# A change to a kernel

A Trainium2 kernel in raw Bass. Each change is traced through the code before it is run; then its result is given, and at the end why.

## The inputs

From the reference program:

~~~python
D_MODEL = 1024
BATCH = 1
SEQ = 512
DEPTH = 2
GRID_W = 64
N_MIXERS = 2
NA_HEADS = 16
NA_HEAD_DIM = D_MODEL // NA_HEADS
NA_KH = 8
NA_KW = 16
DA_HEADS = 8
DA_HEAD_DIM = D_MODEL // (2 * DA_HEADS)
Q_BLOCK = 128
T5_BUCKETS = 32
T5_MAX_DIST = 128
D_FF = 2816
CONV_WIDTH = 3
PLE_DIM = 256
N_NORMS = 5
N_A_LAYERS = (DEPTH + 1) // 2
N_B_LAYERS = DEPTH // 2
EPS = 1e-6
DEPTH_2 = 1
CHUNK = 64
HEAD_DIM = 64
N_MIX_HEADS = D_MODEL // HEAD_DIM
MLA_HEADS = N_MIX_HEADS // 4
RWKV_HEADS = (N_MIX_HEADS - MLA_HEADS) // 2
GDN_HEADS = N_MIX_HEADS - MLA_HEADS - RWKV_HEADS
RWKV_WIDTH = RWKV_HEADS * HEAD_DIM
MLA_WIDTH = MLA_HEADS * HEAD_DIM
GDN_WIDTH = GDN_HEADS * HEAD_DIM
MIX_WIDTH = RWKV_WIDTH + MLA_WIDTH + GDN_WIDTH
RWKV_DECAY_LORA = 64
RWKV_ICLR_LORA = 64
RWKV_GATE_LORA = 128
RWKV_GN_EPS = 64e-5
MLA_NOPE_DIM = 64
MLA_ROPE_DIM = 32
MLA_QK_DIM = MLA_NOPE_DIM + MLA_ROPE_DIM
MLA_V_DIM = HEAD_DIM
MLA_Q_LORA = 256
MLA_KV_LORA = 128
ROPE_BASE = 10000.0
def setup_inputs(seed=0):
    out = dict(first_inputs(seed))
    for name, value in second_inputs(seed + 1).items():
        if name != "x":
            out[name + "_2"] = value
    return out
def setup_inputs(seed=0):
    import zlib
    import numpy as np
    out = dict(_drawn_inputs(seed))
    spreads = {}
    factors = {'t5_table': 3.665,
     'ffn_conv_b': 3.503,
     'rwkv_w2_2': 8.0,
     'rwkv_a0_2': 8.0,
     'rwkv_k_k_2': 2.976,
     'rwkv_k_a_2': 2.774,
     'rwkv_gn_g_2': 8.0,
     'rwkv_gn_b_2': 53.357,
     'mla_q_norm_g_2': 8.0,
     'mla_w_uq_2': 2.777,
     'mla_kv_norm_g_2': 8.0,
     'mla_q_qk_g_2': 8.0,
     'mla_k_qk_g_2': 8.0,
     'gdn_o_norm_g_2': 7.171,
     'ln_ffn_g_2': 4.636,
     'rwkv_r_k_2': 2.807}
    for name, (base, spread) in spreads.items():
        noise = np.random.default_rng([zlib.crc32(name.encode()), seed]).standard_normal(out[name].shape)
        drawn = base * np.exp(spread * noise) if base else spread * noise
        out[name] = jnp.asarray(drawn.astype(out[name].dtype))
    for name, factor in factors.items():
        out[name] = (out[name] * factor).astype(out[name].dtype)
    return out
~~~

## The kernel

This version passes the check below. Parts that the changes do not touch are left out, as marked.

~~~python
import math
from contextlib import ExitStack
import numpy as np
import concourse.bass as bass
from concourse import mybir
F32 = mybir.dt.float32
F32R = mybir.dt.float32r
I32 = mybir.dt.int32
ALU = mybir.AluOpType
ACT = mybir.ActivationFunctionType
AX = mybir.AxisListType
LN_EXP = "natural_log_exp_and_others"
P = 128
S = 512
TT = S // P
D = 1024
# ... lines 17 to 20 left out
NB = GRID_W // QC
# ... lines 22 to 32 left out
CHUNK = 64
NCH = S // CHUNK
MIX_T = 3
MLA_HEADS, MLA_QK, MLA_NOPE, MLA_ROPE = 4, 96, 64, 32
GN_EPS = 64e-5
IN_T = 27
# ... lines 39 to 45 left out
PARAMS = {}
# ... lines 47 to 68 left out
def constants():
# ... lines 70 to 103 left out
    rot = np.zeros((P, 32), np.float32)
# ... lines 105 to 127 left out
        self.sb = lambda name, shape, dt=F32: ctx.enter_context(nc.sbuf_tensor(name, shape, dt))
        self.X = self.sb("X", [P, DT, S])
# ... lines 130 to 138 left out
    def c(self, name, rows=slice(0, P)):
        at, n = CONSTS[name]
        return self.const[rows, at:at + n]
    def p(self, name, j=0, rows=slice(0, P)):
        return self.par[rows, PARAMS[name] + j:PARAMS[name] + j + 1]
# ... lines 144 to 157 left out
class Stage:
# ... lines 159 to 174 left out
    def sb(self, name, shape, dt=F32):
        return self.ctx.enter_context(self.k.nc.sbuf_tensor(f"{self.name}_{name}", shape, dt))
    def ps(self, name, shape):
        return self.ctx.enter_context(self.k.nc.psum_tensor(f"{self.name}_{name}", shape, F32))
class Splitter:
    def __init__(self, k, st, rhs_tiles, rhs_slots=None):
# ... lines 181 to 212 left out
    def link(ins):
        ins.then_inc(sem, 1)
        count[0] += 1
        eng.wait_ge(sem, count[0])
# ... lines 217 to 222 left out
            def _(sp):
                sp.dma_start(k.X[:, :, :], k.dram["xT"].rearrange("(t p) s -> p t s", p=P)).then_inc(loaded, 16)
                for g in range(RING):
                    sp.dma_start(k.ring[:, g, :], k.dram["weights"][g, :, :]).then_inc(k.ring_full[g], 16)
            @block.scalar
            def _(act):
                act.dma_start(k.par[:, :], k.dram["params"]).then_inc(loaded, 16)
                act.dma_start(k.const[:, :], k.dram["consts"]).then_inc(loaded, 16)
                act.wait_ge(loaded, 48)
class Front:
    def __init__(self, k, st, splitter, rhs=None, pre=None, post=None, post_summed=False):
# ... lines 234 to 371 left out
            def _(sp):
                k.refill(sp, n_tiles)
# ... lines 374 to 394 left out
            def _(dve):
                if ev.begin:
                    ev.begin(dve)
                dve.sem_inc(bank_free, 4)
                front.vector(dve)
                two_ahead(dve, n_tiles, lambda turn, c: sp_.split_chunk(dve, turn, c),
                          ev.vector and (lambda turn, j: ev.vector(dve, turn, j)), front.vector_rstd)
            @block.scalar
            def _(act):
                front.scalar(act)
                two_ahead(act, n_tiles, lambda turn, c: sp_.round_chunk(act, turn, c),
                          ev.scalar and (lambda turn, j: ev.scalar(act, turn, j)), front.scalar_rstd)
            if ev.gpsimd or front.gpsimd:
                @block.gpsimd
                def _(pool):
                    if front.gpsimd:
                        front.gpsimd(pool)
                    if ev.gpsimd:
                        ev.gpsimd(pool)
# ... lines 414 to 422 left out
            def _(sp):
                k.refill(sp, n_blocks)
# ... lines 425 to 448 left out
            def _(dve):
                def split(turn, c):
                    sp_.split_rhs(dve, rhs[:, turn * RING + c, :], c % 2, turn * RING + (c + 1))
                    sp_.split_chunk(dve, turn, c)
                split(0, 0)
                split(0, 1)
                two_ahead(dve, n_blocks, split)
                for o in range(0, DT, 2 if dst is not None else 1):
                    wait_tile(dve, o)
                    if dst is not None:
                        dve.tensor_copy(dst[:, o, :], acc[:, o, :])
                    else:
                        dve.tensor_tensor(k.X[:, o, :], k.X[:, o, :], acc[:, o, :], ALU.add)
            @block.scalar
            def _(act):
                def split(turn, c):
                    if c >= 2:
                        act.wait_ge(k.chunk_done, turn * RING + (g0 + c - 1))
                    sp_.round_rhs(act, rhs[:, turn * RING + c, :], c % 2)
                    sp_.round_chunk(act, turn, c)
                split(0, 0)
                split(0, 1)
                two_ahead(act, n_blocks, split)
                if dst is not None:
                    for o in range(1, DT, 2):
                        wait_tile(act, o)
                        act.activation(dst[:, o, :], acc[:, o, :], ACT.Copy)
        k.g += n_blocks
def scaled_out(k, dst, scales=None):
    def evacuation(st, acc, tile_done, bank_free):
        def vector(dve, turn, j):
            tile_done(dve, turn, j)
            scale = 1.0 if scales is None else k.par[:, bass.ds(turn * 4 + (j + PARAMS[scales]), 1)]
# ... lines 482 to 551 left out
def neighborhood(k, qkv, out):
    KEYS = GRID_H * KC
    with Stage(k, "na") as st:
        vt = st.sb("vt", [P, NB, 2, D])
# ... lines 556 to 558 left out
        bias = st.sb("bias", [P, 2, NB, KEYS])
        e = st.sb("e", [P, 2, NB, KEYS])
        et = st.sb("et", [P, 2, 2 * NB, P])
        nmax = st.sb("nmax", [P, 2, NB])
        tot = st.sb("tot", [P, 2, NB])
        inv = st.sb("inv", [P, 2, NB])
        o = st.sb("o", [P, 2, NB, P])
        s_ps = st.ps("s_ps", [P, 2, NB, KEYS])
        t_ps = st.ps("t_ps", [P, 2 * NB, P])
# ... lines 568 to 579 left out
        with k.nc.Block() as block:
            @block.sync
            def _(sp):
                for h in range(NA_HEADS):
                    if h >= 2:
                        sp.wait_ge(bias_done, h - 1)
                    sp.dma_start(rel[:, h % 2, :], k.dram["window_bias"][h, :, :]).then_inc(rel_loaded[h % 2], 16)
# ... lines 587 to 655 left out
            def _(act):
# ... lines 657 to 662 left out
                for h in range(NA_HEADS + 1):
# ... lines 664 to 669 left out
                    if h < NA_HEADS:
                        act.wait_ge(maxed, h + 1)
                        for b in range(NB):
                            act.activation(e[:, h % 2, b, :], e[:, h % 2, b, :], ACT.Exp, bias=nmax[:, h % 2, b:b + 1],
                                           accum_out=tot[:, h % 2, b:b + 1]).then_inc(exped, 1)
# ... lines 675 to 715 left out
def differential(k, qkv, out):
    W = 896
    NBLK = DA_HEADS * TT
    with Stage(k, "da") as st:
        vt = st.sb("vt", [P, TT, D])
# ... lines 721 to 733 left out
        nmax = st.sb("nmax", [P, 2, 2])
        tot = st.sb("tot", [P, 2, 2])
        inv = st.sb("inv", [P, 2, 2])
        sq = st.sb("sq", [P, 2, S])
        ms = st.sb("ms", [P, DA_HEADS // 2, S])
        s_ps = st.ps("s_ps", [P, 2, 2, S])
        t_ps = st.ps("t_ps", [P, TT, P])
# ... lines 741 to 750 left out
        with k.nc.Block() as block:
            @block.sync
            def _(sp):
                sp.dma_start(table[:, :], k.dram["t5_table"]).then_inc(loaded, 16)
                sp.dma_start(lam[:, :, :], bass.AP(k.dram["da_lambda"].tensor, 0, [[0, P], [1, 256]])).then_inc(loaded, 16)
                sp.wait_ge(t5_out, 2)
                sp.dma_start(scr, t5[:, :]).then_inc(stored, 16)
                sp.wait_ge(stored, 16)
                for h in range(DA_HEADS):
                    if h >= 2:
                        sp.wait_ge(flip_ps, 2 * (h - 1))
                    sp.dma_start(raw[:, h % 2, :], bass.AP(scr.tensor, h * 1024, [[1, P], [1, W]])).then_inc(
                        rel_loaded[h % 2], 16)
# ... lines 764 to 875 left out
            def _(act):
# ... lines 877 to 910 left out
                for n in range(NBLK + 3):
# ... lines 912 to 926 left out
                    if n < NBLK:
                        act.wait_ge(maxed, n + 1)
                        for m in range(2):
                            act.activation(e[:, n % 2, m, :], e[:, n % 2, m, :], ACT.Exp, bias=nmax[:, n % 2, m:m + 1],
                                           accum_out=tot[:, n % 2, m:m + 1]).then_inc(exped, 1)
# ... lines 932 to 954 left out
            def _(sp):
                sp.dma_start(pt[:, :, :], k.dram["pT"][layer].rearrange("(t p) s -> p t s", p=P)).then_inc(loaded, 16)
                k.refill(sp, DT + 2)
# ... lines 958 to 1004 left out
            def _(act):
                front.scalar(act)
                for f in range(DT):
                    sp_.round_chunk(act, 0, f + 2)
                    if f == 0:
                        front.scalar_rstd(act)
                        act.wait_ge(loaded, 16)
                        for b in range(PLE_T):
                            sp_.round_rhs(act, pt[:, b, :], DT + b)
                    act.wait_ge(scaled, f + 1)
                    act.activation(gate[:, f, :], pre[:, f % 2, :], ACT.Sigmoid).then_inc(gated, 1)
            @block.gpsimd
            def _(pool):
                front.gpsimd(pool)
                for f in range(DT):
                    pool.wait_ge(prod_done, f + 1)
                    pool.tensor_tensor(k.X[:, f, :], k.X[:, f, :], prod[:, f % 2, :], ALU.add).then_inc(added, 1)
# ... lines 1022 to 1037 left out
G_Q, G_K, G_V, G_GATE, MISC = 14, 17, 20, 23, 26
ROOT_E = math.exp(-0.5)
def rwkv_features(k, pi, kr, bi, ki, pc):
    with Stage(k, "rw") as st:
# ... lines 1042 to 1053 left out
        ld, cw, ew, en, sq = (st.sb(n, [P, 2, S]) for n in ("ld", "cw", "ew", "en", "sq"))
# ... lines 1055 to 1061 left out
        with k.nc.Block() as block:
            @block.sync
            def _(sp):
                sp.dma_start(lora[:, :, :], k.dram["lora"]).then_inc(loaded, 16)
            @block.tensor
            def _(pe):
                pe.wait_ge(loaded, 16)
                pe.wait_ge(tw_done, 1)
                pe.wait_ge(sg_done, 1)
                for i in range(MIX_T):
                    col = slice(i * P, i * P + P)
                    if i >= 1:
                        pe.wait_ge(gates, 3 * i)
                    pe.matmul(lw_ps[:, :], lora[0:64, 0, col], tw[0:64, :], start=True, stop=True).then_inc(lora_done, 1)
                    pe.matmul(la_ps[:, :], lora[64:128, 1, col], z(R_WA, slice(64, 128)), start=True, stop=True).then_inc(lora_done, 1)
                    pe.matmul(lg_ps[:, :], lora[:, 2, col], sg[:, :], start=True, stop=True).then_inc(lora_done, 1)
                    pe.wait_ge(squared, i + 1)
                    pe.matmul(ss_ps[:, :], k.c("heads"), sq[:, i % 2, :], start=True, stop=True).then_inc(ss_done, 1)
                    pe.wait_ge(rk_done, i + 1)
                    pe.matmul(bs_ps[:, :], k.c("heads"), cw[:, i % 2, :], start=True, stop=True).then_inc(bs_done, 1)
# ... lines 1082 to 1110 left out
            def _(dve):
# ... lines 1112 to 1119 left out
                for i in range(MIX_T):
# ... lines 1121 to 1143 left out
                    dve.tensor_tensor(pi[:, R_K + i, :], bs_ps[:, :], z(R_V + i), ALU.mult).then_inc(tile_done, 1)
                dve.wait_ge(tile_done, MIX_T)
def delta_features(k, pi, kb, qd, rows, cols, el):
    with Stage(k, "gd") as st:
# ... lines 1148 to 1153 left out
        sq = st.sb("sq", [P, 2, S])
# ... lines 1155 to 1161 left out
        with k.nc.Block() as block:
            @block.scalar
            def _(act):
                for t in range(9):
                    act.activation(cv(t), pi[:, G_Q + t, :], ACT.Copy, scale=k.p("gc3", t)).then_inc(c0, 1)
                act.activation(rows[hr, 1, :], pi[32:38, MISC, :], ACT.Sigmoid).then_inc(beta_done, 1)
                act.activation(ea[hr, 0:1], k.p("a_log", 0, hr), ACT.Exp).then_inc(beta_done, 1)
                act.wait_ge(x_done, 2)
                act.activation(sp_[hr, :], ax[hr, :], ACT.Exp).then_inc(e_done, 1)
                act.wait_ge(e_done, 1)
                act.activation(sp_[hr, :], sp_[hr, :], ACT.Ln, bias=1.0).then_inc(l_done, 1)
                act.wait_ge(gl_done, 1)
                act.activation(rows[hr, 2, :], rows[hr, 0, :], ACT.Exp).then_inc(rows_done, 1)
                act.activation(rows[hr, 3, :], gl[hr, :], ACT.Exp).then_inc(rows_done, 1)
                for t in range(9):
                    act.wait_ge(conv_done, 3 * t + 3)
                    act.activation(pi[:, G_Q + t, :], cv(t), ACT.Silu).then_inc(silued, 1)
                for n in range(6):
# ... lines 1180 to 1183 left out
                    act.activation(sq[:, n % 2, :], pi[:, G_Q + n, :], ACT.Square).then_inc(squared, 1)
                    act.wait_ge(ss_done, n + 1)
                    act.activation(sq[:, n % 2, :], ss_ps[:, :], ACT.Ln, bias=k.eps[:, 0:1]).then_inc(ln_done, 1)
                    act.wait_ge(ln_done, n + 1)
                    act.activation(sq[:, n % 2, :], sq[:, n % 2, :], ACT.Exp, scale=-0.5).then_inc(rn_done, 1)
            @block.tensor
            def _(pe):
# ... lines 1191 to 1199 left out
                for n in range(6):
# ... lines 1201 to 1203 left out
                    pe.matmul(ss_ps[:, :], k.c("heads"), sq[:, n % 2, :], start=True, stop=True).then_inc(ss_done, 1)
# ... lines 1205 to 1211 left out
            def _(dve):
                link = linker(dve, chain)
                dve.tensor_scalar(x[hr, :], pi[hr, MISC, :], k.p("dt", 0, hr), None, ALU.add).then_inc(x_done, 1)
# ... lines 1215 to 1222 left out
                dve.tensor_tensor_scan(rows[hr, 0, :], k.c("restart", hr), sp_[hr, :], 0.0, ALU.mult, ALU.add).then_inc(gc_done, 1)
# ... lines 1224 to 1227 left out
                for t in range(9):
                    dve.wait_ge(c0, t + 1)
                    for n, lag in enumerate((1, 2, 3)):
                        dve.scalar_tensor_tensor(out=cv(t, slice(lag, S)), in0=pi[:, G_Q + t, 0:S - lag], scalar=k.p(f"gc{3 - lag}", t),
                                                 in1=cv(t, slice(lag, S)), op0=ALU.mult, op1=ALU.add).then_inc(conv_done, 1)
# ... lines 1233 to 1236 left out
                for n in range(6):
# ... lines 1238 to 1242 left out
                    else:
                        dve.tensor_tensor(pi[:, G_Q + n, :], pi[:, G_Q + n, :], sq[:, n % 2, :], ALU.mult).then_inc(normed, 1)
# ... lines 1245 to 1253 left out
def chunk_operators(k, name, b, kr, ki, v, rd, scratch, mt, n0, qt, y0, delta=None, pc=None):
    U8 = 2 * TT
    with Stage(k, name) as st:
# ... lines 1257 to 1266 left out
        ps = st.ps("ps", [P, 8, S])
# ... lines 1268 to 1284 left out
        with k.nc.Block() as block:
            @block.tensor
            def _(pe):
                for i in range(MIX_T):
                    previous_pair(pe, i)
                    srcs = [b[:, i, :], v[:, i, :]] + ([] if delta else [ki[:, i, :]])
                    for n, src in enumerate(srcs):
                        for t in range(TT):
                            mm = pe.transpose(units(n)[:, t, :], src[:, t * P:t * P + P], k.c("ident"))
                        mm.then_inc(s["turned"], 1)
                    if not delta:
                        for t in range(TT):
                            mm = pe.transpose(units(3)[:, t, :], kr[:, i, t, 0, :], k.c("ident"))
                        mm.then_inc(s["turned"], 1)
# ... lines 1299 to 1302 left out
                    for h in range(2):
# ... lines 1304 to 1306 left out
                        mm.then_inc(s["a_ps"], 1)
# ... lines 1308 to 1340 left out
                    for lv in range(LV):
                        n = LV * i + lv
                        pe.wait_ge(s["masked"], n + 1)
# ... lines 1344 to 1392 left out
                    for c in range(2):
# ... lines 1394 to 1400 left out
                        mm.then_inc(s["n_ps"], 1)
            @block.scalar
            def _(act):
                for i in range(MIX_T):
                    previous_pair(act, i)
                    if not delta:
                        for n, dst in enumerate((b_tok, v_tok, ki_tok)):
                            act.wait_ge(s["turned"], NTR * i + n + 1)
                            act.activation(dst[:, :, :], units(n), ACT.Copy).then_inc(s["tok_out"], 1)
                        act.wait_ge(s["turned"], NTR * i + 4)
                        act.activation(kx[:, :, 0:64].rearrange("p (h t) d -> p t h d", h=2),
                                       units(3).rearrange("p t (h d) -> p t h d", h=2), ACT.Copy).then_inc(s["tok_out"], 1)
                    else:
                        for h in range(2):
                            c = slice(TT * h, TT * h + TT)
                            act.wait_ge(s["dif"], 16 * i + 8 * h + 8)
                            act.activation(dec[:, c, :], dec[:, c, :], ACT.Exp, scale=-1.0).then_inc(s["dec_done"], 1)
                            act.activation(dect[:, c, :], dect[:, c, :], ACT.Exp).then_inc(s["dec_done"], 1)
                    if not delta:
                        act.wait_ge(s["x1_ps"], i + 1)
                        act.activation(kx[:, :, 64:128], ps[:, 6, :].rearrange("p (u d) -> p u d", d=64), ACT.Copy).then_inc(s["x1_out"], 1)
                    for lv in range(LV):
                        n = LV * i + lv
                        for h in range(2):
# ... lines 1425 to 1429 left out
                            act.activation(XT[:, TT * h:TT * h + TT, :], units(h), ACT.Copy).then_inc(s["xt_out"], 1)
                    for h in range(2):
                        act.wait_ge(s["wu_ps"], 2 * i + h + 1)
                        c = slice(TT * h, TT * h + TT)
                        if delta:
                            act.activation(M[:, c, 64:128], units(6 + h)[:, :, 64:128], ACT.Copy).then_inc(s["chain"], 1)
                            act.activation(M[:, c, 0:64], units(6 + h)[:, :, 0:64], ACT.Copy, scale=-1.0).then_inc(s["wu_out"], 1)
                        else:
                            act.activation(M[:, c, :], units(6 + h), ACT.Copy, scale=-1.0).then_inc(s["wu_out"], 1)
                    act.wait_ge(s["y_ps"], i + 1)
                    act.activation(y0[:, i, :], ps[:, 1, :], ACT.Copy).then_inc(s["y_out"], 1)
            @block.gpsimd
            def _(pool):
                for i in range(MIX_T):
# ... lines 1444 to 1452 left out
                    for lv in range(LV):
# ... lines 1454 to 1457 left out
                        pool.tensor_tensor(M[:, :, :], A, over(mask, U8), ALU.mult).then_inc(s["masked"], 1)
            @block.vector
            def _(dve):
# ... lines 1461 to 1464 left out
                for i in range(MIX_T):
                    previous_pair(dve, i)
                    if delta:
# ... lines 1468 to 1479 left out
                        dve.wait_ge(s["turned"], NTR * i + 2)
# ... lines 1481 to 1485 left out
                    for h in range(2):
                        dve.wait_ge(s["a_ps"], 2 * i + h + 1)
# ... lines 1488 to 1506 left out
                        start(dve.tensor_tensor(U[:, c, :], over(k.c("ident")), U[:, c, :], ALU.subtract))
# ... lines 1508 to 1520 left out
                        start(dve.tensor_tensor(T[:, c, :], over(k.c("ident")), T[:, c, :], ALU.subtract))
# ... lines 1522 to 1536 left out
                    dve.tensor_tensor(qt[:, i, :].rearrange("p (t s) -> p t s", s=P), units(0), rdi, ALU.add).then_inc(s["q_out"], 1)
                    for c in range(2):
                        dve.wait_ge(s["mt_ps"], 2 * i + c + 1)
                        if delta:
                            dve.wait_ge(s["di_done"], i + 1)
                            add = di[:, c:NCH:2, :]
                        else:
                            add = k.c("ident2").unsqueeze(1).broadcast_to([P, TT, CHUNK])
                        dve.tensor_tensor(mt[:, i, c:NCH:2, :], ps[:, 2 + c, 0:256].rearrange("p (t d) -> p t d", d=64), add, ALU.add).then_inc(s["mt_out"], 1)
                    for c in range(2):
                        dve.wait_ge(s["n_ps"], 2 * i + c + 1)
# ... lines 1548 to 1553 left out
def recurrence(k, mt, n0, pc, qt, y0):
    NP = 2 * MIX_T
    with Stage(k, "rec") as st:
        state = st.sb("state", [P, NCH, NP, CHUNK])
        ys = st.sb("ys", [P, NP, S])
        s_ps = st.ps("s_ps", [P, 2, S])
# ... lines 1560 to 1563 left out
        with k.nc.Block() as block:
# ... lines 1565 to 1583 left out
            def _(dve):
                for h in range(2):
                    dve.memset(state[64 * h:64 * h + 64, 0, :, :], 0.0).then_inc(ready, 1)
                for c in range(NCH - 1):
                    for h in range(2):
                        r = slice(64 * h, 64 * h + 64)
                        dve.wait_ge(stepped, 2 * c + h + 1)
                        nxt = state[r, c + 1, :, :]
                        dve.tensor_tensor(nxt, s_ps[r, h, 0:W].rearrange("p (n d) -> p n d", d=CHUNK),
                                          pc[r, :, c:c + 1].broadcast_to([64, NP, CHUNK]), ALU.mult).then_inc(scaled, 1)
                    for h in range(2):
                        r = slice(64 * h, 64 * h + 64)
                        dve.wait_ge(scaled, 2 * c + h + 1)
                        nxt = state[r, c + 1, :, :]
                        dve.tensor_tensor(nxt, nxt, n0[r, :, c, :], ALU.add).then_inc(ready, 1)
            @block.scalar
            def _(act):
                for c in range(NCH):
                    for h in range(2):
                        r = slice(64 * h, 64 * h + 64)
                        act.wait_ge(y_done, 2 * c + h + 1)
                        act.activation(ys[r, :, c * CHUNK:c * CHUNK + CHUNK],
                                       y_ps[r, c % 2, h, 0:W].rearrange("p (n d) -> p n d", d=CHUNK), ACT.Copy).then_inc(y_out, 1)
            @block.gpsimd
            def _(pool):
                pool.wait_ge(y_out, 2 * NCH)
                for n in range(NP):
                    pool.tensor_tensor(y0[n], y0[n], ys[:, n, :], ALU.add).then_inc(added, 1)
def mixer_ends(k, pi, y):
    with Stage(k, "fin") as st:
        d, sq, o = (st.sb(n, [P, 2, S]) for n in ("d", "sq", "o"))
        sgate = st.sb("sgate", [P, MIX_T, S])
        m_ps, v_ps = st.ps("m_ps", [P, S]), st.ps("v_ps", [P, S])
        mean_done, d_done, squared, var_done, ln_done, rs_done, chain, out_done, silued = (st.sem(n) for n in (
            "mean_done", "d_done", "squared", "var_done", "ln_done", "rs_done", "chain", "out_done", "silued"))
        NP = 2 * MIX_T
        with k.nc.Block() as block:
            @block.tensor
            def _(pe):
                for n in range(NP):
                    if n < MIX_T:
                        if n:
                            pe.wait_ge(d_done, n)
                        pe.matmul(m_ps[:, :], k.c("heads"), y[n], start=True, stop=True).then_inc(mean_done, 1)
                    pe.wait_ge(squared, n + 1)
                    if n:
                        pe.wait_ge(ln_done, n)
                    pe.matmul(v_ps[:, :], k.c("heads"), sq[:, n % 2, :], start=True, stop=True).then_inc(var_done, 1)
            @block.scalar
            def _(act):
                for j in range(MIX_T):
                    act.activation(sgate[:, j, :], pi[:, G_GATE + j, :], ACT.Silu).then_inc(silued, 1)
                for n in range(NP):
                    if n < MIX_T:
                        act.wait_ge(d_done, n + 1)
                    if n >= 2:
                        act.wait_ge(out_done, n - 1)
                    act.activation(sq[:, n % 2, :], d[:, n % 2, :] if n < MIX_T else y[n], ACT.Square).then_inc(squared, 1)
                    act.wait_ge(var_done, n + 1)
                    eps = 1 if n < MIX_T else 0
                    act.activation(sq[:, n % 2, :], v_ps[:, :], ACT.Ln, scale=1.0 / 64, bias=k.eps[:, eps:eps + 1]).then_inc(ln_done, 1)
                    act.wait_ge(ln_done, n + 1)
                    act.activation(sq[:, n % 2, :], sq[:, n % 2, :], ACT.Exp, scale=-0.5).then_inc(rs_done, 1)
            @block.vector
            def _(dve):
                link = linker(dve, chain)
                def centre(n):
                    dve.wait_ge(mean_done, n + 1)
                    dve.scalar_tensor_tensor(out=d[:, n % 2, :], in0=m_ps[:, :], scalar=-1.0 / 64, in1=y[n],
                                             op0=ALU.mult, op1=ALU.add).then_inc(d_done, 1)
                centre(0)
                for n in range(NP):
# ... lines 1656 to 1659 left out
                    if n < MIX_T:
                        link(dve.scalar_tensor_tensor(out=o[:, b, :], in0=d[:, b, :], scalar=k.p("gn_g", n), in1=sq[:, b, :],
                                                      op0=ALU.mult, op1=ALU.mult))
                        link(dve.scalar_tensor_tensor(out=o[:, b, :], in0=o[:, b, :], scalar=k.p("gn_b", n), in1=pi[:, R_K + n, :],
                                                      op0=ALU.add, op1=ALU.add))
                        dve.tensor_tensor(k.H[:, n, :], o[:, b, :], pi[:, R_R + n, :], ALU.mult).then_inc(out_done, 1)
                    else:
                        link(dve.scalar_tensor_tensor(out=o[:, b, :], in0=y[n], scalar=k.p("o_norm"), in1=sq[:, b, :],
                                                      op0=ALU.mult, op1=ALU.mult))
                        dve.wait_ge(silued, MIX_T)
                        dve.tensor_tensor(k.H[:, 2 + n, :], o[:, b, :], sgate[:, n - MIX_T, :], ALU.mult).then_inc(out_done, 1)
TWO_PI = 2 * math.pi
C1 = 6.28125
C2 = 0.0019350051879882812
C3 = TWO_PI - C1 - C2
ROUND = 1.5 * 2 ** 23
PI_BELOW = float(np.nextafter(np.float32(math.pi), np.float32(0)))
def latent(k, pi):
    with Stage(k, "mla") as st:
        uq = st.sb("uq", [P, 2, 384])
        ukv = st.sb("ukv", [P, 512])
        pos = st.sb("pos", [P, S], I32)
        ang, nn, r, sn, cs = (st.sb(n, [P, S]) for n in ("ang", "nn", "r", "sn", "cs"))
        cg = st.sb("cg", [P, 3, S])
        sq = st.sb("sq", [P, 3, S])
        rs = st.sb("rs", [P, 2, S])
        qk = st.sb("qk", [P, 2 * MLA_HEADS, S])
        gqs = st.sb("gqs", [P, 1])
# ... lines 1688 to 1703 stand in the diff
        rr = slice(MLA_NOPE, MLA_QK)
        NB_ = MLA_HEADS * TT
        with k.nc.Block() as block:
            @block.sync
            def _(sp):
                sp.dma_start(uq[:, :, :], k.dram["w_uq"]).then_inc(s["loaded"], 16)
                sp.dma_start(ukv[:, :], k.dram["w_ukv"]).then_inc(s["loaded"], 16)
                sp.dma_start(pos[rr, :], bass.AP(k.dram["positions"].tensor, 0, [[0, MLA_ROPE], [1, S]])).then_inc(s["kloaded"], 16)
            @block.tensor
            def _(pe):
                pe.wait_ge(s["squared"], 2)
                pe.matmul(a_ps[:, 0, :], k.c("ones"), sq[:, 0, :], start=True, stop=False)
                pe.matmul(a_ps[:, 0, :], k.c("ones"), sq[:, 1, :], start=False, stop=True).then_inc(s["sum_done"], 1)
                pe.wait_ge(s["squared"], 3)
                pe.matmul(a_ps[:, 1, :], k.c("ones"), sq[:, 2, :], start=True, stop=True).then_inc(s["sum_done"], 1)
                pe.wait_ge(s["loaded"], 32)
                pe.wait_ge(s["cg_done"], 3)
                for n in range(10):
                    if n < 2:
                        pe.wait_ge(s["ln_done"], 2)
                    else:
                        pe.wait_ge(s["up_out"], n - 1)
                    if n < 4:
                        for b in range(2):
                            mm = pe.matmul(a_ps[q96, n % 2, :], uq[:, b, MLA_QK * n:MLA_QK * n + MLA_QK], cg[:, b, :],
                                           start=b == 0, stop=b == 1)
                    elif n < 8:
                        mm = pe.matmul(a_ps[0:64, n % 2, :], ukv[:, 64 * (n - 4):64 * (n - 4) + 64], cg[:, 2, :], start=True, stop=True)
# ... lines 1732 to 1776 stand in the diff
                        mm.then_inc(s["weighed"], 1)
            @block.scalar
            def _(act):
                act.preload_act_table_set(LN_EXP)
                for j in range(3):
                    act.activation(sq[:, j, :], pi[:, M_Q + j, :], ACT.Square).then_inc(s["squared"], 1)
                for j, n in enumerate((256, 128)):
                    act.wait_ge(s["sum_done"], j + 1)
                    act.activation(rs[:, j, :], a_ps[:, j, :], ACT.Ln, scale=1.0 / n, bias=k.eps[:, 0:1]).then_inc(s["ln_done"], 1)
# ... lines 1786 to 1832 stand in the diff
                for j in range(3):
                    dve.tensor_scalar(cg[:, j, :], pi[:, M_Q + j, :], k.p("q_norm", j) if j < 2 else k.p("kv_norm"), None,
                                      ALU.mult).then_inc(s["cg_done"], 1)
                link(dve.tensor_scalar(gqs[:, :], k.p("q_qk"), MLA_QK ** -0.5, None, ALU.mult))
                dve.wait_ge(s["kloaded"], 16)
                link(dve.tensor_copy(ang[rr, :], pos[rr, :]))
                link(dve.tensor_scalar(ang[rr, :], ang[rr, :], k.c("inv_freq", rr), None, ALU.mult))
                link(dve.tensor_scalar(nn[rr, :], ang[rr, :], 1.0 / TWO_PI, None, ALU.mult))
                link(dve.tensor_scalar(nn[rr, :], nn[rr, :], ROUND, None, ALU.add))
                link(dve.tensor_scalar(nn[rr, :], nn[rr, :], -ROUND, None, ALU.add))
                link(dve.scalar_tensor_tensor(out=r[rr, :], in0=nn[rr, :], scalar=-C1, in1=ang[rr, :], op0=ALU.mult, op1=ALU.add))
                link(dve.scalar_tensor_tensor(out=r[rr, :], in0=nn[rr, :], scalar=-C2, in1=r[rr, :], op0=ALU.mult, op1=ALU.add))
                link(dve.scalar_tensor_tensor(out=r[rr, :], in0=nn[rr, :], scalar=-C3, in1=r[rr, :], op0=ALU.mult, op1=ALU.add))
                dve.tensor_scalar(r[rr, :], r[rr, :], PI_BELOW, -PI_BELOW, ALU.min, ALU.max).then_inc(s["trig"], 1)
                dve.wait_ge(s["rs_done"], 2)
                for n in range(10):
                    dve.wait_ge(s["up_ps"], n + 1)
# ... lines 1850 to 1888 stand in the diff
        relu = st.sb("relu", [P, 4, S])
        relu_free = st.sem("relu_free")
        def begin(dve):
            dve.sem_inc(relu_free, 4)
        def vector(dve, turn, j):
            tile_done(dve, turn, j)
            dve.wait_ge(relu_free, turn * 4 + (j + 1))
            dve.scalar_tensor_tensor(out=relu[:, j % 4, :], in0=acc[:, j % 4, :], scalar=0.0, in1=k.rstd[:, :],
                                     op0=ALU.max, op1=ALU.mult).then_inc(bank_free, 1)
        def scalar(act, turn, j):
            act.wait_ge(bank_free, turn * 4 + (j + 5))
            act.activation(mid[:, turn * 4 + j, :], relu[:, j % 4, :], ACT.Square).then_inc(relu_free, 1)
        return Evacuation(vector, scalar, begin=begin)
    return evacuation
def hybrid(k):
    with ExitStack() as ctx:
        def sb(name, shape):
            return ctx.enter_context(k.nc.sbuf_tensor(name, shape, F32))
        pi = sb("pi", [P, IN_T, S])
        project(k, "in2", IN_T, None, scaled_out(k, pi), pre="ln_mix")
        with ExitStack() as ctx2:
            def sb2(name, shape, c=ctx2):
                return c.enter_context(k.nc.sbuf_tensor(name, shape, F32))
# ... lines 1912 to 1916 left out
            with ExitStack() as ctx3:
                ki = sb2("ki", [P, MIX_T, S], ctx3)
                rwkv_features(k, pi, kr, bi, ki, pc[:, a, :])
                v = pi[:, R_V:R_V + MIX_T, :]
                chunk_operators(k, "rwc", bi, kr, ki, v, kr, k.H, mt[:, a], n0[:, a], bi, v, pc=pc[:, a, :])
            with ExitStack() as ctx3:
# ... lines 1923 to 1926 left out
                delta_features(k, pi, kr, qd, rows, cols, el)
                gk, gv = pi[:, G_K:G_K + MIX_T, :], pi[:, G_V:G_V + MIX_T, :]
# ... lines 1929 to 1932 left out
                    def _(dve):
                        dve.memset(pc[:, b, :], 1.0)
            y = [v[:, i, :] for i in range(MIX_T)] + [gv[:, i, :] for i in range(MIX_T)]
            recurrence(k, mt, n0, pc, [bi[:, i, :] for i in range(MIX_T)] + [gk[:, i, :] for i in range(MIX_T)], y)
        mixer_ends(k, pi, y)
        latent(k, pi)
# ... lines 1939 to 1943 left out
def build(nc, dram, stop=99):
    with ExitStack() as ctx:
        k = Program(nc, ctx, dram)
        k.eps = k.sb("eps", [P, 4])
        with Stage(k, "eps") as st:
            with nc.Block() as block:
                @block.vector
                def _(dve):
                    for j, v in enumerate((EPS, GN_EPS, -math.pi / 2, 0.0)):
                        dve.memset(k.eps[:, j:j + 1], v)
# ... lines 1954 to 1960 left out
        with Stage(k, "end") as st:
            stored = st.sem("stored")
            with nc.Block() as block:
                @block.sync
                def _(sp):
                    sp.dma_start(dram["outT"].rearrange("(t p) s -> p t s", p=P), k.X[:, :, :]).then_inc(stored, 16)
                    sp.wait_ge(stored, 16)
# ... lines 1968 to 2045 left out
~~~

## The check

Each version is built for the chip and then run in the instruction-level simulator with its race detector on. The run must end, and the outputs must be finite and agree with the reference within bounds. A version can fail by a data race, a semaphore race, a deadlock, NaN or inf, wrong values, a read of memory that it has not written, or a refusal by the build. The simulator fills memory that was never written with NaN and refuses most reads of bytes that still belong to an earlier tile.

## Change 1, to the kernel above

~~~diff
--- before.py
+++ after.py
@@ -1688,16 +1688,15 @@
         t2 = st.sb("t2", [P, 2, S])
         v = st.sb("v", [P, 2, S])
         vt = st.sb("vt", [P, TT, 256])
-        e = st.sb("e", [P, 2, S])
+        e = st.sb("e", [P, 3, S])
         et = st.sb("et", [P, 2, TT, P])
-        nmax, tot, inv = (st.sb(n, [P, 2]) for n in ("nmax", "tot", "inv"))
+        nmax, tot, inv = (st.sb(n, [P, 3]) for n in ("nmax", "tot", "inv"))
         a_ps = st.ps("a_ps", [P, 2, S])
-        n_ps = st.ps("n_ps", [P, S])
         s_ps = st.ps("s_ps", [P, 2, S])
         t_ps = st.ps("t_ps", [P, TT, P])
         o_ps = st.ps("o_ps", [P, 2, S])
         names = ("loaded", "kloaded", "cg_done", "squared", "sum_done", "ln_done", "rs_done", "up_ps", "up_out", "qsq", "qsum", "qln", "qrs",
-                 "qn", "rot_ps", "rc_done", "rope", "trig", "sin_done", "sin2_done", "cs_done", "chain", "v_turned", "vt_out", "scored", "score_out", "masked",
+                 "qn", "rot_ps", "rc_done", "rope", "trig", "sin_done", "key_rope", "cos_done", "cos_times", "v_turned", "vt_out", "scored", "score_out", "masked",
                  "maxed", "exped", "inverted", "w_done", "turned", "et_out", "weighed", "o_out")
         s = {n: st.sem(n) for n in names}
         q96 = slice(0, MLA_QK)
@@ -1732,45 +1731,50 @@
                     else:
                         mm = pe.matmul(a_ps[:, n % 2, :], ukv[:, 256 + P * (n - 8):256 + P * (n - 8) + P], cg[:, 2, :], start=True, stop=True)
                     mm.then_inc(s["up_ps"], 1)
+                def rotate(n):
+                    pe.wait_ge(s["qn"], n + 1)
+                    if n >= 2:
+                        pe.wait_ge(s["rc_done"], n - 1)
+                    pe.matmul(a_ps[rr, n % 2, :], k.c("rot", rr), qk[rr, n, :], start=True, stop=True).then_inc(s["rot_ps"], 1)
                 for n in range(8):
                     pe.wait_ge(s["qsq"], n + 1)
-                    if n:
-                        pe.wait_ge(s["qln"], n)
-                    pe.matmul(n_ps[q96, :], k.c("ones", q96)[:, q96], sq[q96, n % 2, :], start=True, stop=True).then_inc(s["qsum"], 1)
-                for n in range(8):
-                    pe.wait_ge(s["qn"], n + 1)
-                    pe.wait_ge(s["up_out"], 10)
                     if n >= 2:
-                        pe.wait_ge(s["rc_done"], 2 * (n - 1))
-                    pe.matmul(a_ps[rr, n % 2, :], k.c("rot", rr), qk[rr, n, :], start=True, stop=True).then_inc(s["rot_ps"], 1)
-                for t in range(TT):
-                    if t:
-                        pe.wait_ge(s["vt_out"], t)
-                    for j in range(2):
-                        mm = pe.transpose(t_ps[:, j, :], v[:, j, t * P:t * P + P], k.c("ident"))
-                    mm.then_inc(s["v_turned"], 1)
+                        pe.wait_ge(s["qln"], n - 1)
+                    pe.matmul(s_ps[q96, n % 2, :], k.c("ones", q96)[:, q96], sq[q96, n % 3, :], start=True, stop=True).then_inc(s["qsum"], 1)
+                    if n < TT:
+                        pe.wait_ge(s["up_out"], 10)
+                        if n:
+                            pe.wait_ge(s["vt_out"], n)
+                        for j in range(2):
+                            mm = pe.transpose(t_ps[:, j, :], v[:, j, n * P:n * P + P], k.c("ident"))
+                        mm.then_inc(s["v_turned"], 1)
+                    if n >= 2:
+                        rotate(n - 2)
+                rotate(6)
+                rotate(7)
                 pe.wait_ge(s["vt_out"], TT)
-                for n in range(NB_ + 1):
+                pe.wait_ge(s["rope"], 8)
+                for n in range(NB_ + 3):
                     if n < NB_:
                         h, i = divmod(n, TT)
-                        pe.wait_ge(s["rope"], 8)
                         if n >= 2:
                             pe.wait_ge(s["score_out"], n - 1)
                         pe.matmul(s_ps[:, n % 2, 0:P * (i + 1)], qk[q96, h, i * P:i * P + P], qk[q96, 4 + h, 0:P * (i + 1)],
                                   start=True, stop=True).then_inc(s["scored"], 1)
-                    if n:
-                        g = n - 1
+                    g = n - 2
+                    if 0 <= g < NB_:
                         h, i = divmod(g, TT)
                         pe.wait_ge(s["w_done"], g + 1)
                         if g:
                             pe.wait_ge(s["et_out"], g)
                         for t in range(i + 1):
-                            mm = pe.transpose(t_ps[:, t, :], e[:, g % 2, t * P:t * P + P], k.c("ident"))
+                            mm = pe.transpose(t_ps[:, t, :], e[:, g % 3, t * P:t * P + P], k.c("ident"))
                         mm.then_inc(s["turned"], 1)
+                    g = n - 3
+                    if g >= 0:
+                        h, i = divmod(g, TT)
                         pe.wait_ge(s["et_out"], g + 1)
                         hr = slice(64 * (h % 2), 64 * (h % 2) + 64)
-                        if i == 0 and h == 2:
-                            pe.wait_ge(s["o_out"], 1)
                         for t in range(i + 1):
                             mm = pe.matmul(o_ps[hr, h // 2, i * P:i * P + P], vt[:, t, 64 * h:64 * h + 64], et[:, g % 2, t, :],
                                            start=t == 0, stop=t == i)
@@ -1786,47 +1790,56 @@
                 for j in range(2):
                     act.wait_ge(s["ln_done"], 2)
                     act.activation(rs[:, j, :], rs[:, j, :], ACT.Exp, scale=-0.5).then_inc(s["rs_done"], 1)
-                for n in range(8):
-                    act.wait_ge(s["up_out"], n + 1)
-                    if n >= 4 and n < 5:
-                        act.wait_ge(s["kloaded"], 16)
-                    if n >= 2:
-                        act.wait_ge(s["qn"], n - 1)
-                    else:
-                        act.wait_ge(s["sum_done"], 2)
-                    if n >= 4:
-                        act.activation(qk[rr, n, :], pi[0:32, MISC, :], ACT.Copy).then_inc(s["chain"], 1)
-                        act.wait_ge(s["chain"], n - 3)
-                    act.activation(sq[q96, n % 2, :], qk[q96, n, :], ACT.Square).then_inc(s["qsq"], 1)
-                    act.wait_ge(s["qsum"], n + 1)
-                    act.activation(sq[q96, n % 2, :], n_ps[q96, :], ACT.Ln, scale=1.0 / MLA_QK, bias=k.eps[q96, 0:1]).then_inc(s["qln"], 1)
-                    act.wait_ge(s["qln"], n + 1)
-                    act.activation(sq[q96, n % 2, :], sq[q96, n % 2, :], ACT.Exp, scale=-0.5).then_inc(s["qrs"], 1)
                 act.wait_ge(s["trig"], 1)
                 act.activation(sn[rr, :], r[rr, :], ACT.Sin).then_inc(s["sin_done"], 1)
                 act.activation(cs[rr, :], r[rr, :], ACT.Sin, scale=0.5).then_inc(s["sin_done"], 1)
-                for t in range(TT):
-                    act.wait_ge(s["v_turned"], t + 1)
-                    act.activation(vt[:, t, :], t_ps[:, 0:2, :].rearrange("p a b -> p (a b)"), ACT.Copy).then_inc(s["vt_out"], 1)
+                act.preload_act_table_set(LN_EXP)
+                def square(n):
+                    act.wait_ge(s["up_out"], n + 1)
+                    if n >= 4:
+                        act.wait_ge(s["key_rope"], n - 3)
+                    if n >= 3:
+                        act.wait_ge(s["qn"], n - 2)
+                    act.activation(sq[q96, n % 3, :], qk[q96, n, :], ACT.Square).then_inc(s["qsq"], 1)
+                act.wait_ge(s["sum_done"], 2)
+                square(0)
+                for n in range(8):
+                    if n < 7:
+                        square(n + 1)
+                    act.wait_ge(s["qsum"], n + 1)
+                    act.activation(sq[q96, n % 3, :], s_ps[q96, n % 2, :], ACT.Ln, scale=1.0 / MLA_QK, bias=k.eps[q96, 0:1]).then_inc(s["qln"], 1)
+                    act.wait_ge(s["qln"], n + 1)
+                    act.activation(sq[q96, n % 3, :], sq[q96, n % 3, :], ACT.Exp, scale=-0.5).then_inc(s["qrs"], 1)
+                    if n < TT:
+                        act.wait_ge(s["v_turned"], n + 1)
+                        act.activation(vt[:, n, :], t_ps[:, 0:2, :].rearrange("p a b -> p (a b)"), ACT.Copy).then_inc(s["vt_out"], 1)
                 def head_out(pair):
                     act.wait_ge(s["weighed"], 2 * TT * (pair + 1))
                     act.activation(k.H[:, 3 + pair, :], o_ps[:, pair, :], ACT.Copy).then_inc(s["o_out"], 1)
-                for n in range(NB_ + 1):
-                    if n < NB_:
-                        h, i = divmod(n, TT)
-                        act.wait_ge(s["maxed"], n + 1)
-                        act.activation(e[:, n % 2, 0:P * (i + 1)], e[:, n % 2, 0:P * (i + 1)], ACT.Exp, bias=nmax[:, n % 2:n % 2 + 1],
-                                       accum_out=tot[:, n % 2:n % 2 + 1]).then_inc(s["exped"], 1)
-                    if n:
-                        g = n - 1
+                for n in range(NB_ + 2):
+                    g = n - 2
+                    if g >= 0:
                         h, i = divmod(g, TT)
                         act.wait_ge(s["turned"], g + 1)
                         if g >= 2:
                             act.wait_ge(s["weighed"], g - 1)
                         act.activation(et[:, g % 2, 0:i + 1, :], t_ps[:, 0:i + 1, :], ACT.Copy).then_inc(s["et_out"], 1)
-                    if n == 2 * TT + 1:
+                    if n < NB_:
+                        h, i = divmod(n, TT)
+                        act.wait_ge(s["maxed"], n + 1)
+                        act.activation(e[:, n % 3, 0:P * (i + 1)], e[:, n % 3, 0:P * (i + 1)], ACT.Exp, bias=nmax[:, n % 3:n % 3 + 1],
+                                       accum_out=tot[:, n % 3:n % 3 + 1]).then_inc(s["exped"], 1)
+                    if n == 2 * TT + 4:
                         head_out(0)
                 head_out(1)
+            @block.gpsimd
+            def _(pool):
+                for n in range(4, 8):
+                    pool.tensor_copy(qk[rr, n, :], pi[0:32, MISC, :]).then_inc(s["key_rope"], 1)
+                for n in range(8):
+                    pool.wait_ge(s["cos_done"], 1)
+                    pool.wait_ge(s["rot_ps"], n + 1)
+                    pool.tensor_tensor(qk[rr, n, :], qk[rr, n, :], cs[rr, :], ALU.mult).then_inc(s["cos_times"], 1)
             @block.vector
             def _(dve):
                 link = linker(dve, s["inverted"])
@@ -1850,39 +1863,43 @@
                     rows = q96 if n < 4 else slice(0, 64) if n < 8 else slice(0, P)
                     dst = qk[rows, n, :] if n < 8 else v[:, n - 8, :]
                     dve.tensor_tensor(dst, a_ps[rows, n % 2, :], rs[rows, 0 if n < 4 else 1, :], ALU.mult).then_inc(s["up_out"], 1)
-                for n in range(8):
-                    dve.wait_ge(s["qrs"], n + 1)
-                    dve.scalar_tensor_tensor(out=qk[q96, n, :], in0=qk[q96, n, :], scalar=gqs[q96, :] if n < 4 else k.p("k_qk", 0, q96),
-                                             in1=sq[q96, n % 2, :], op0=ALU.mult, op1=ALU.mult).then_inc(s["qn"], 1)
                 dve.wait_ge(s["sin_done"], 2)
                 link(dve.tensor_tensor(cs[rr, :], cs[rr, :], cs[rr, :], ALU.mult))
-                link(dve.tensor_scalar(cs[rr, :], cs[rr, :], -2.0, 1.0, ALU.mult, ALU.add))
-                for n in range(8):
-                    dve.wait_ge(s["rot_ps"], n + 1)
-                    dve.tensor_tensor(t2[rr, n % 2, :], a_ps[rr, n % 2, :], sn[rr, :], ALU.mult).then_inc(s["rc_done"], 1)
-                    dve.tensor_tensor(qk[rr, n, :], qk[rr, n, :], cs[rr, :], ALU.mult).then_inc(s["rc_done"], 1)
-                    dve.wait_ge(s["rc_done"], 2 * n + 2)
-                    dve.tensor_tensor(qk[rr, n, :], qk[rr, n, :], t2[rr, n % 2, :], ALU.add).then_inc(s["rope"], 1)
+                dve.tensor_scalar(cs[rr, :], cs[rr, :], -2.0, 1.0, ALU.mult, ALU.add).then_inc(s["cos_done"], 1)
+                for n in range(10):
+                    if n < 8:
+                        dve.wait_ge(s["qrs"], n + 1)
+                        dve.scalar_tensor_tensor(out=qk[q96, n, :], in0=qk[q96, n, :], scalar=gqs[q96, :] if n < 4 else k.p("k_qk", 0, q96),
+                                                 in1=sq[q96, n % 3, :], op0=ALU.mult, op1=ALU.mult).then_inc(s["qn"], 1)
+                    g = n - 2
+                    if g >= 0:
+                        if g >= 2:
+                            dve.wait_ge(s["rope"], g - 1)
+                        dve.wait_ge(s["rot_ps"], g + 1)
+                        dve.tensor_tensor(t2[rr, g % 2, :], a_ps[rr, g % 2, :], sn[rr, :], ALU.mult).then_inc(s["rc_done"], 1)
+                        dve.wait_ge(s["rc_done"], g + 1)
+                        dve.wait_ge(s["cos_times"], g + 1)
+                        dve.tensor_tensor(qk[rr, g, :], qk[rr, g, :], t2[rr, g % 2, :], ALU.add).then_inc(s["rope"], 1)
                 for n in range(NB_ + 1):
                     if n < NB_:
                         h, i = divmod(n, TT)
                         dve.wait_ge(s["scored"], n + 1)
-                        if n >= 2:
-                            dve.wait_ge(s["turned"], n - 1)
+                        if n >= 3:
+                            dve.wait_ge(s["turned"], n - 2)
                         if i:
-                            dve.tensor_copy(e[:, n % 2, 0:P * i], s_ps[:, n % 2, 0:P * i]).then_inc(s["masked"], 1)
+                            dve.tensor_copy(e[:, n % 3, 0:P * i], s_ps[:, n % 2, 0:P * i]).then_inc(s["masked"], 1)
                         else:
                             dve.sem_inc(s["masked"], 1)
-                        dve.tensor_tensor(e[:, n % 2, P * i:P * i + P], s_ps[:, n % 2, P * i:P * i + P], k.c("mla_mask"), ALU.add).then_inc(s["score_out"], 1)
+                        dve.tensor_tensor(e[:, n % 3, P * i:P * i + P], s_ps[:, n % 2, P * i:P * i + P], k.c("mla_mask"), ALU.add).then_inc(s["score_out"], 1)
                         dve.wait_ge(s["masked"], n + 1)
                         dve.wait_ge(s["score_out"], n + 1)
-                        dve.tensor_reduce(nmax[:, n % 2:n % 2 + 1], e[:, n % 2, 0:P * (i + 1)], AX.X, ALU.max, negate=True).then_inc(s["maxed"], 1)
+                        dve.tensor_reduce(nmax[:, n % 3:n % 3 + 1], e[:, n % 3, 0:P * (i + 1)], AX.X, ALU.max, negate=True).then_inc(s["maxed"], 1)
                     if n:
                         g = n - 1
                         h, i = divmod(g, TT)
                         dve.wait_ge(s["exped"], g + 1)
-                        link(dve.reciprocal(inv[:, g % 2:g % 2 + 1], tot[:, g % 2:g % 2 + 1]))
-                        dve.tensor_scalar(e[:, g % 2, 0:P * (i + 1)], e[:, g % 2, 0:P * (i + 1)], inv[:, g % 2:g % 2 + 1], None,
+                        link(dve.reciprocal(inv[:, g % 3:g % 3 + 1], tot[:, g % 3:g % 3 + 1]))
+                        dve.tensor_scalar(e[:, g % 3, 0:P * (i + 1)], e[:, g % 3, 0:P * (i + 1)], inv[:, g % 3:g % 3 + 1], None,
                                           ALU.mult).then_inc(s["w_done"], 1)
 def relu_squared(k, mid):
     def evacuation(st, acc, tile_done, bank_free):
~~~

### Trace

1. The hunks in order.
 - Allocation: `e` grows from 2 to 3 slots and `nmax, tot, inv` from 2 to 3 columns. The one-bank `n_ps` goes. Names `sin2_done`, `cs_done`, `chain` are replaced by `key_rope`, `cos_done`, `cos_times`.
 - PE: the sums go to `s_ps[q96, n % 2]`, read `sq[.., n % 3]`, and are interleaved with the v transposes (`t_ps`) and `rotate(n - 2)` (`a_ps[rr]`). The attention loop becomes `NB_ + 3` trips: score n, transpose n-2, weigh n-3. The `o_out` wait is dropped.
 - ACT: Sin moves ahead, then a table preload, `square` one ahead, the vt copy interleaved; et copy of g = n-2 comes before exp n; `head_out(0)` at n = 12.
 - Pool: a new block copies the key rope and multiplies by `cs`.
 - DVE: norm and rope are merged with lag 2; slots become `% 3`.

2. Removed names. Does any line still use `n_ps` or `s["chain"]`? No line of `latent` is omitted from the print. `link = linker(dve, s["inverted"])` uses a kept name, and no `chain` or `n_ps` remains. PSUM: a 2, s 2, t 1 (4·128·4 = 2 KiB), o 2 = 7 banks, formerly 8. SBUF grows by 2 KiB plus a few bytes. Semaphore count is unchanged (three out, three in).

3. Slots of `sq`. These first hold the input squares, read by the `a_ps` sums; `act.wait_ge(s["sum_done"], 2)` precedes `square(0)`. `square(3)` writes slot 0 and waits `qn` ≥ 1, the DVE read of slot 0. `square(7)` writes slot 1 and waits `qn` ≥ 5, the read by n = 4, slot 1. Ln n overwrites slot n % 3 only after `qsum` n+1, which is PE's read; Exp waits `qln` n+1. The slots close.

4. Banks of `s_ps` in the norm phase. Sum n = 2 writes bank 0 and waits `qln` ≥ 1, Ln of n = 0. Sum 7 waits `qln` ≥ 6, Ln of 5, bank 1. The PSUM page of the Trainium skill names two engines on one bank and quadrant as a collision; here ACT and PE are on opposite banks, or ordered. The first score writes bank 0 after `pe.wait_ge(s["rope"], 8)`, which follows `qn` 8, `qrs` 8 and `qln` 8, so both Ln reads are finished.

5. Key rope rows. `square(4)` reads `qk[q96, 4]`: rows 0–63 come from DVE (`up_out` ≥ 5), rows 64–95 from Pool (`key_rope` ≥ 1). `square(7)` wants 8 and 4. The DVE writes for n = 4..7 use `slice(0, 64)`, so Pool and DVE touch disjoint rows. DVE's later in-place norm waits `qrs` n+1, which follows the square and hence `key_rope`.
 Is the Pool copy legal? Operands are in SBUF, fp32, 32 partitions starting at 0 and 64. GpSimd cannot touch PSUM, and neither Pool instruction does: `cs`, `qk` and `pi` are SBUF. Source and destination belong to different cores' native partitions. The Trainium skill's GPSIMD page gives the native 16-partition split and does not say that a shifted start is refused; this remains an open risk rather than a shown fault. Its warning about one Pool instruction reading what another core wrote does not bite at once: the copies read `pi`, and the multiplications read `qk` rows after a DVE rewrite.

6. `rotate` and `a_ps`. `rotate(0)` runs in trip n = 2, after `up_out` ≥ 10 in trip 0, so both banks are drained. `rotate(2)` waits `rc_done` ≥ 1, the t2 read of g = 0, same bank; `rotate(7)` waits 6, the read of g = 5. Formerly `rc_done` rose twice per head; now DVE raises it once per g, and its own wait is g+1. Counts agree.

7. The rope product. DVE norm n writes `qk[rr]`, `qn`; PE reads, `rot_ps`; Pool waits `rot_ps` n+1 and `cos_done` 1, multiplies, `cos_times`; DVE waits `cos_times` g+1 and `rc_done` g+1, then adds. Every read and write of `qk[rr, g]` is chained. `cs` is squared under `link`, then the affine raises `cos_done`; DVE does not read `cs` again. `t2[g % 2]` is rewritten at g = 2 after `rope` ≥ 1. The arithmetic is x·cos + rot(x)·sin, as before.

8. Deadlock in the norm phase? ACT reaches `trig` after giving `rs_done`; DVE gives `trig` before waiting `rs_done`, so no cycle. DVE's ten `up_out` trips need only PE's matmuls and `rs_done`; `sin_done` comes from ACT without an `up_out` wait.
 Trip 0: square(0), square(1), PE sum 0, `up_out` 10, transposes, `v_turned` 1; ACT Ln, Exp, vt copy, `vt_out` 1; DVE `qn` 1.
 Trip 2: ACT square(3) needs `qn` 1, present; PE sum 2 (`qln` 1), transposes after `vt_out` 2, `rotate(0)` (`qn` 1). DVE norm 2, then g = 0 with `rot_ps` 1.
 Trip 4: square(5) needs `qn` 3; DVE trip 2 produced that before its rope part. PE sum 4, then `rotate(2)`: `qn` 3, `rc_done` 1.
 Trip 7: sum 7, `rotate(5)`, then `rotate(6)`, `rotate(7)` with `qn` 8 and `rc_done` 6. DVE trip 9 takes `rot_ps` 8. All drain.

9. v transposes. `t_ps` trip n ≥ 1 waits `vt_out` n; the first attention transpose follows `vt_out` ≥ 4. `v` is complete at `up_out` 10.

10. Attention slots. DVE n = 3 rewrites e slot 0 after `turned` ≥ 1, the transpose of g = 0; n = 15 waits 13, g = 12, slot 0. `nmax` column n % 3 was read by exp n-3, whose `exped` DVE awaited at its g step. `tot` column is rewritten by exp n after `maxed` n+1, later than the linked reciprocal n-3. `et` slot g % 2 is rewritten after `weighed` ≥ g-1, the weigh of g-2. `t_ps` for transpose g waits `et_out` g.

11. Progress of attention. n = 2: PE score 2 (`score_out` 1), transpose 0 after `w_done` 1, which DVE gives in trip 1 from `exped` 1. ACT n = 2: `turned` 1, et copy, then `maxed` 3, which DVE gives since `scored` 3 precedes the transpose.
 n = 3: transpose 1, weigh 0 on `et_out` 1. ACT n = 10 needs `turned` 9 (PE n = 10) and `weighed` 7 (PE n = 9). Last: PE n = 17 transposes 15, ACT n = 17 copies, PE n = 18 weighs 15, `head_out(1)` sees 16. PE n = 16 skips the score and DVE n = 16 yields `w_done` 16.

12. The dropped `o_out` wait. Heads 2 and 3 write `o_ps[.., 1, ..]`, bank 1; `head_out(0)` reads bank 0 after `weighed` ≥ 8. At ACT n = 12, PE n = 10 has already been enabled by `et_out` 8, so no stall. Different banks, no collision.

13. Tables. Sin runs before `preload_act_table_set(LN_EXP)`; afterwards only Square, Ln, Exp and Copy run, functions already used under that set earlier in the block.

14. Weighing. No data race, cycle, count mismatch or unwritten read was found. The riskiest new access is the Pool's in-place multiply of `qk[rr, n, :]`, closed before by `pool.wait_ge(s["rot_ps"], n + 1)` and after by `dve.wait_ge(s["cos_times"], g + 1)`. What remains is the Pool copy from partition 0 to partition 64, against which no stated rule stands. The forecast is a pass.

Verdict before the run: it passes the check (chance of passing: 88 in 100).

### Result

The version passed the check.

## Why change 1 passed

A near version deadlocked:

~~~text
DeadlockException: Deadlock detected!
simulate(): machine quiescent with 21 timeline(s) still parked — deadlock:
  core 0 I-12814: parked on SemWait { wait: SyncWait { sync_type: semaphore, id: 129, ant_name: Some("mla_vt_out"), wait_mode: sem_ge_imm, wait_value: Some(1), wait_reg: None }, receive_overhead_ns: 29 }
  core 0 I-13051: parked on SemWait { wait: SyncWait { sync_type: semaphore, id: 116, ant_name: Some("mla_qsum"), wait_mode: sem_ge_imm, wait_value: Some(1), wait_reg: None }, receive_overhead_ns: 8 }
[cut]
~~~

From that version to this one:

~~~diff
--- before.py
+++ after.py
@@ -1732,11 +1732,4 @@
                         mm = pe.matmul(a_ps[:, n % 2, :], ukv[:, 256 + P * (n - 8):256 + P * (n - 8) + P], cg[:, 2, :], start=True, stop=True)
                     mm.then_inc(s["up_ps"], 1)
-                for t in range(TT):
-                    pe.wait_ge(s["up_out"], 10)
-                    if t:
-                        pe.wait_ge(s["vt_out"], t)
-                    for j in range(2):
-                        mm = pe.transpose(t_ps[:, j, :], v[:, j, t * P:t * P + P], k.c("ident"))
-                    mm.then_inc(s["v_turned"], 1)
                 def rotate(n):
                     pe.wait_ge(s["qn"], n + 1)
@@ -1749,4 +1742,11 @@
                         pe.wait_ge(s["qln"], n - 1)
                     pe.matmul(s_ps[q96, n % 2, :], k.c("ones", q96)[:, q96], sq[q96, n % 3, :], start=True, stop=True).then_inc(s["qsum"], 1)
+                    if n < TT:
+                        pe.wait_ge(s["up_out"], 10)
+                        if n:
+                            pe.wait_ge(s["vt_out"], n)
+                        for j in range(2):
+                            mm = pe.transpose(t_ps[:, j, :], v[:, j, n * P:n * P + P], k.c("ident"))
+                        mm.then_inc(s["v_turned"], 1)
                     if n >= 2:
                         rotate(n - 2)
~~~

The place that could most easily have broken is PE's order between the norm sums and the v transposes. On ACT the copy that raises `vt_out` stands inside the norm loop, after `act.wait_ge(s["qsum"], n + 1)`, the Ln and the Exp. PE must therefore issue sum n before it waits for copy n.

The passing version does this. In trip 0 it issues the `qsum` matmul, then transposes (`v_turned` 1), with no `vt_out` wait because of `if n:`. ACT can finish Ln, Exp and copy 0. Trip 1 issues sum 1 first and only then meets `pe.wait_ge(s["vt_out"], n)` with 1.

The near version put all four trips of transposes, two in each, ahead of the norm loop. Its t = 1 trip waits `vt_out` ≥ 1, while ACT waits `qsum` ≥ 1 and the first sum stands behind PE's wait. Of its 21 parked timelines the message as printed shows two, and they are these waits, "mla_vt_out" with value 1 and "mla_qsum" with value 1. It names no engine; by the code they are PE and ACT. The two hunks move only those transposes.

The deciding rule comes from the code: each engine's program runs its waits in the written order, and the two waits form a cycle. The other waits traced, in the rope and attention loops, can be met as counted.

On a chip. No chip run of this version is shown, and a pass in the simulator leaves that open.

The trace in hindsight. The forecast was right. Step 8 decided it: trip 0 with "PE sum 0, up_out 10, transposes, v_turned 1" is the very order that the near version lacked.

Step 5 is false in "Source and destination belong to different cores' native partitions". Cores count from each operand's start partition, so 32 partitions from 0 and 32 from 64 use the same two cores. The build's acceptance settles the doubt about the shifted copy in the checker.

Step 13 is false in "functions already used under that set earlier in the block": Square, Ln and Exp are, but Copy now first appears after the second preload. The skill's ScalarE page puts copy in every set.

The other counts hold when recounted. Step 14 ranks the Pool multiply riskiest and passes over the transpose order.

To carry over. When one engine's copies are moved into a loop behind another wait, check that the producing engine issues what meets that wait before it first waits on those copies, trip by trip.
